# A change to a kernel

A Trainium2 kernel in Tile for eight cores. Each change is traced through the code before it is run; then its result is given, and at the end why.

## The inputs

From the reference program:

~~~python
D_MODEL = 1024
BATCH = 1
SEQ = 1024
DEPTH = 2
GRID_W = 64
HEAD_DIM = D_MODEL // 16
GROUP_W = 4 * HEAD_DIM
MIX_WIDTH = 4 * GROUP_W
N_HEADS_A = 4
N_KV_A = 2
GQA_GROUP = N_HEADS_A // N_KV_A
N_HEADS_B = 4
MLA_Q_RANK = 3 * HEAD_DIM
MLA_KV_RANK = 2 * HEAD_DIM
MLA_NOPE = HEAD_DIM
MLA_ROPE = HEAD_DIM // 2
MLA_V = HEAD_DIM
N_HEADS_C = 4
DIFF_QK = HEAD_DIM // 2
DIFF_V = HEAD_DIM
N_HEADS_D = 4
NA_ROWS_MAX = 8
NA_COLS = 16
D_FF = 4 * D_MODEL
Q_BLOCK = 128
ROPE_BASE = 10000.0
EPS = 1e-6
A_COLS = (N_HEADS_A + 2 * N_KV_A) * HEAD_DIM
B_COLS = MLA_Q_RANK + MLA_KV_RANK + MLA_ROPE
C_COLS = 3 * GROUP_W
D_COLS = 3 * GROUP_W
IN_COLS = A_COLS + B_COLS + C_COLS + D_COLS
SPLITS = (A_COLS, A_COLS + B_COLS, A_COLS + B_COLS + C_COLS)
kernel_name = 'hybrid_parallel_heads_encoder'
_drawn_inputs = setup_float32
def setup_float32(seed: int = 0) -> dict:
    key = jax.random.key(0)
    ks = jax.random.split(key, 26)
    L = DEPTH
    def dense(k, fan_in, fan_out):
        return jax.random.normal(k, (L, fan_in, fan_out), jnp.float32) * fan_in ** -0.5
    def gain(k, dim):
        return 1.0 + 0.02 * jax.random.normal(k, (L, dim), jnp.float32)
    def small(k, shape, sc):
        return sc * jax.random.normal(k, shape, jnp.float32)
    return {
        'x': jax.random.normal(ks[0], (BATCH, SEQ, D_MODEL), jnp.float32),
        'norm_mix_pre': gain(ks[1], D_MODEL),
        'norm_mix_post': gain(ks[2], D_MODEL),
        'norm_mlp_pre': gain(ks[3], D_MODEL),
        'norm_mlp_post': gain(ks[4], D_MODEL),
        'w_in': dense(ks[5], D_MODEL, IN_COLS),
        'a_q_norm': gain(ks[6], HEAD_DIM),
        'a_k_norm': gain(ks[7], HEAD_DIM),
        'b_cq_norm': gain(ks[8], MLA_Q_RANK),
        'b_ckv_norm': gain(ks[9], MLA_KV_RANK),
        'b_w_uq': dense(ks[10], MLA_Q_RANK, N_HEADS_B * (MLA_NOPE + MLA_ROPE)),
        'b_w_ukv': dense(ks[11], MLA_KV_RANK, N_HEADS_B * (MLA_NOPE + MLA_V)),
        'c_lambda_q1': small(ks[12], (L, DIFF_QK), 0.1),
        'c_lambda_k1': small(ks[13], (L, DIFF_QK), 0.1),
        'c_lambda_q2': small(ks[14], (L, DIFF_QK), 0.1),
        'c_lambda_k2': small(ks[15], (L, DIFF_QK), 0.1),
        'd_rel_bias': small(ks[16], (L, N_HEADS_D, 2 * NA_ROWS_MAX - 1, 2 * NA_COLS - 1), 0.1),
        'g_out_a': gain(ks[17], GROUP_W),
        'g_out_b': gain(ks[18], GROUP_W),
        'g_out_c': gain(ks[19], DIFF_V),
        'g_out_d': gain(ks[20], GROUP_W),
        'w_out': dense(ks[21], MIX_WIDTH, D_MODEL),
        'w_up': dense(ks[22], D_MODEL, D_FF),
        'w_down': dense(ks[23], D_FF, D_MODEL),
    }
def setup_float32(seed=0):
    import zlib
    import numpy as np
    out = dict(_drawn_inputs(seed))
    spreads = {}
    factors = {'norm_mix_post': 2.98,
     'norm_mlp_pre': 3.546,
     'norm_mlp_post': 3.646,
     'a_q_norm': 7.639,
     'a_k_norm': 7.103,
     'b_cq_norm': 8.0,
     'b_ckv_norm': 3.879,
     'c_lambda_q2': 3.657,
     'c_lambda_k2': 2.975,
     'g_out_a': 5.992,
     'g_out_b': 6.314,
     'g_out_c': 8.0,
     'g_out_d': 6.119}
    for name, (base, spread) in spreads.items():
        noise = np.random.default_rng([zlib.crc32(name.encode()), seed]).standard_normal(out[name].shape)
        drawn = base * np.exp(spread * noise) if base else spread * noise
        out[name] = __import__('jax').numpy.asarray(drawn.astype(out[name].dtype))
    for name, factor in factors.items():
        out[name] = (out[name] * factor).astype(out[name].dtype)
    return out
def setup_inputs():
    return {k: jnp.asarray(v).astype(jnp.bfloat16) for k, v in setup_float32(0).items()}
~~~

## The kernel

This version passes the check below. Parts that the changes do not touch are left out, as marked.

~~~python
import math
from contextlib import ExitStack
import numpy as np
import ml_dtypes
import concourse.bass as bass
from concourse import mybir
from concourse.libnrt import PhysicalAddress, get_dma_mask_from_physical, logical_to_physical_core_id
dt = mybir.dt
AF = mybir.ActivationFunctionType
AL = mybir.AluOpType
AX = mybir.AxisListType.X
BF = dt.bfloat16
HF = dt.float16
F32 = dt.float32
L = 2
EPS = 1e-6
NEG = -30000.0
NARM = 256
FLOOR = 1.0e-25
LIMIT = 1536
PVLAG = 2
def phys(logical, parity):
    return logical_to_physical_core_id(logical, parity, trn_type="TRN2")
ALL8 = [list(range(8))]
def input_shard_spec():
    return {
        "x": (None, ("core_a", "core_b", "hbm"), None),
        "w_up": (None, None, ("core_b", "hbm")),
        "w_down": (None, ("core_b", "hbm"), None),
    }
def _tables():
    b16 = ml_dtypes.bfloat16
    t = np.arange(1024)
    inv = 10000.0 ** (-np.arange(0, 32, 2, dtype=np.float32) / 32)
    inv = inv.astype(np.float32)
    def cs(pos):
        a = pos.astype(np.float32)[:, None] * inv[None, :]
        return np.cos(a).astype(np.float32), np.sin(a).astype(np.float32)
    cr, sr = cs(t // 64)
    cc, sc = cs(t % 64)
# ... lines 41 to 71 left out
    for p in range(8):
        sb = min(max(p - 2, 0), 3)
        for qr in range(128):
# ... lines 75 to 80 left out
            m[lo:lo + 8, c0:c0 + 16] = 0.0
    return dict(rope=rope, aq=aq.reshape(32, 512).astype(np.float16), ak=akx.reshape(256, 4096).astype(np.float16),
                sq=sq.astype(np.float16), mask=mask.reshape(1024, 640).astype(b16),
                zero=np.zeros((136, 128), b16))
def kernel(tc, ins, outs):
    nc = tc.nc
    tb = {k: nc.inline_tensor(v, name="tbl_" + k) for k, v in _tables().items()}
    with ExitStack() as es:
        cp = es.enter_context(tc.tile_pool(name="const", bufs=1))
        wp = es.enter_context(tc.tile_pool(name="wts", bufs=12))
        gp = es.enter_context(tc.tile_pool(name="gat", bufs=1))
        ap_ = es.enter_context(tc.tile_pool(name="act", bufs=1))
        sp = es.enter_context(tc.tile_pool(name="small", bufs=2))
        pp = es.enter_context(tc.tile_pool(name="psum", bufs=1, space=bass.MemoryType.PSUM))
        dp = es.enter_context(tc.tile_pool(name="dram", bufs=1, space=bass.MemoryType.DRAM))
        _body(tc, nc, ins, outs, tb, cp, wp, gp, ap_, sp, pp, dp)
def _body(tc, nc, ins, outs, tb, cp, wp, gp, ap_, sp, pp, dp):
    P = 128
    pid = nc.sync.partition_id()
    pidg = nc.gpsimd.partition_id()
    sbg = nc.gpsimd.snap((0x33321000 >> (pidg * 4)) & 3, min_val=0, max_val=3)
    zrow = nc.sync.snap(((0x01222234 >> (pid * 4)) & 7) * 2, min_val=0, max_val=8)
    def SP(shape, dtype, name):
        big = math.prod(shape[1:]) * (4 if dtype == F32 else 2) >= 768
        return sp.tile(shape, dtype, name=name, tag={"tC0": "axn", "tC1": "at1", "oc": "at2", "ocsq": "asq"}.get(name, name), bufs=1 if big else 2)
    shared_ps = {}
    PS = lambda tag, name: shared_ps[tag] if tag in shared_ps else pp.tile([P, 512], F32, tag=tag, bufs={"S": 3, "T": 3, "V": 2}[tag], name=name)
    nc.scalar.preload_act_table_set("natural_log_exp_and_others")
    x = ap_.tile([P, 1024], F32, name="xres")
    xb = ap_.tile([P, 1024], BF, tag="yt", bufs=2, name="xb")
    nc.sync.dma_start(out=xb[:], in_=ins["x"][0])
    R1 = cp.tile([16, 128], BF, name="R1")
    nc.scalar.dma_start(out=R1[:], in_=ins["norm_mix_pre"].rearrange("l (k p) -> (l k) p", p=P))
    idt = cp.tile([P, 128], HF, name="idt")
    nc.scalar.dma_start(out=idt[:], in_=tb["sq"][:, 0:128])
    sqt = cp.tile([P, 640], HF, name="sqt")
    ident, J, bdiag = idt[:], sqt[:, 0:128], sqt[:, 128:640]
    R1b = cp.tile([6, 128], BF, name="R1b")
    nc.vector.memset(R1b[:], 0.0)
    G1 = cp.tile([P, 32], F32, name="G1")
    G1b = cp.tile([P, 8], F32, name="G1b")
    G2 = cp.tile([P, 32], F32, name="G2")
    epst = cp.tile([P, 1], F32, name="epst")
    nc.vector.memset(epst[:], EPS)
    last = []
    def after(ins_, dep):
        tc.add_manual_dep(ins_.ins, dep.ins.name, mybir.DependencyInfo(mybir.DependencyClass.Sync, mybir.DependencyReason.DATA), reason="order")
    def wdma(out, in_, dep=None):
        ins_ = nc.sync.dma_start(out=out, in_=in_)
        if dep is not None:
            after(ins_, dep)
        if len(last) >= 3:
            tc.add_manual_dep(ins_.ins, last[-3].ins.name,
                              mybir.DependencyInfo(mybir.DependencyClass.Sync, mybir.DependencyReason.DATA),
                              reason="throttle")
        last.append(ins_)
    def load_win(l, lo, hi, dep=None):
        w = hi - lo
        t = wp.tile([P, 8, w], BF, tag="w", name="w_in_c")
        wdma(t[:], ins["w_in"][l].rearrange("(k p) n -> p k n", p=P)[:, :, lo:hi], dep)
        return t
    def load_win_all(l, between=None, part=None, c=None, dep=None):
        c = {} if c is None else c
        for nm, lo, hi in (("ck", 1120, 1376), ("cv", 1376, 1632), ("b", 512, 864), ("akv", 256, 512),
                           ("cq", 864, 1120), ("dk", 1888, 2144), ("dv", 2144, 2400),
                           ("aq", 0, 256), ("dq", 1632, 1888))[slice(None) if part is None else part]:
            if nm == "b":
                c[nm] = []
                for kh in range(2):
                    t = wp.tile([P, 4, 352], BF, tag="w", name="w_in_c")
                    wdma(t[:], ins["w_in"][l].rearrange("(k p) n -> p k n", p=P)[:, 4 * kh:4 * kh + 4, lo:hi])
                    c[nm].append(t)
            else:
                c[nm] = load_win(l, lo, hi, dep)
# ... lines 155 to 158 left out
    W = [dict(), dict()]
    def pb(nme, n):
        a_ = ins[nme][0:1, 0:1]
        return bass.AP(a_.tensor, a_.offset, [[0, P], [n, L], [1, n]])
    rope = cp.tile([P, 256], F32, name="rope")
    wuq = cp.tile([P, L, 2, 384], BF, name="wuq")
    wukv = cp.tile([P, L, 512], BF, name="wukv")
    gag = cp.tile([P, L, 2, 64], BF, name="gag")
    lamv = cp.tile([P, L, 4, 32], BF, name="lamv")
    mask = cp.tile([P, 640], BF, name="mask")
    R2 = cp.tile([32, 128], BF, name="R2")
    nc.vector.memset(R2[:], 0.0)
    gpost = cp.tile([P, L, 2, 1024], BF, name="gpost")
    hin = [gp.tile([P, 8, 128], HF, name="hin%d" % i) for i in range(3)]
    pin = [gp.tile([P, 1024], HF, name="pin%d" % i) for i in range(3)]
    id16 = cp.tile([P, 128], HF, name="id16")
    nc.scalar.mul(id16[:], ident, 16.0)
    KA = gp.tile([P, 8, 2, 128], HF, name="KA")
    KB = gp.tile([P, 8, 4, 128], HF, name="KB")
    KC = gp.tile([P, 8, 4, 128], HF, name="KC")
    KD = gp.tile([64, 8, 4, 128], HF, name="KD")
    KDw = gp.tile([P, 5, 4, 128], HF, name="KDw")
    VA = gp.tile([P, 8, 130], HF, name="VA")
    VB = gp.tile([P, 8, 262], HF, name="VB")
    VC = gp.tile([P, 8, 262], HF, name="VC")
    VD = gp.tile([P, 8, 260], HF, name="VD")
    VDw = gp.tile([P, 5, 260], HF, name="VDw")
    KAo = gp.tile([64, 2, 128], HF, name="KAo")
    KBo = gp.tile([96, 4, 128], HF, name="KBo")
    KCo = gp.tile([P, 4, 128], HF, name="KCo")
    KDo = gp.tile([64, 4, 128], HF, name="KDo")
    VAo = gp.tile([P, 2, 65], HF, name="VAo")
    VBx = gp.tile([P, 262], HF, name="VBx")
    VBo = VBx[:, 0:260].rearrange("p (h d) -> p h d", d=65)
    VCx = gp.tile([P, 262], HF, name="VCx")
    VCo = VCx[:, 0:260].rearrange("p (h d) -> p h d", d=65)
    VDo = gp.tile([P, 4, 65], HF, name="VDo")
    for t in (VAo, VBx, VCx, VDo):
        nc.gpsimd.memset(t[:], 1.0)
    sel = cp.tile([P, 4], BF, name="sel")
# ... lines 199 to 201 left out
    sel2 = cp.tile([P, 2], BF, name="sel2")
# ... lines 203 to 205 left out
    relb = cp.tile([60, L, 31], BF, name="relb")
    ones1 = cp.tile([P, 1], BF, name="ones1")
    nc.vector.memset(ones1[:], 1.0)
    onesr = cp.tile([1, P], BF, name="onesr")
    nc.vector.memset(onesr[:], 1.0)
    nc.vector.memset(KCo[:], 0.0)
    QA = gp.tile([P, 4, 128], HF, name="QA")
    QB = gp.tile([P, 4, 128], HF, name="QB")
    QC = gp.tile([P, 4, 2, 128], HF, name="QC")
    QD = gp.tile([P, 4, 128], HF, name="QD")
# ... lines 216 to 221 left out
    nmX = {"A": cp.tile([P, 4, 65], HF, name="nmXA"), "D": cp.tile([P, 4, 65], HF, name="nmXD"),
           "B": cp.tile([P, 4, 97], HF, name="nmXB"), "C0": cp.tile([P, 2, 97], HF, name="nmXC0"),
           "C1": cp.tile([P, 2, 97], HF, name="nmXC1")}
    for t in nmX.values():
        nc.gpsimd.memset(t[:], 0.0)
    Z = [dp.tile([4, 34, 128], BF, name="Z%d" % l) for l in range(L)]
    Bq = [cp.tile([P, 4, 640], BF, name="Bq%d" % l) for l in range(L)]
    def bias_zero(l):
        nc.sync.dma_start(out=Z[l][:].rearrange("h r (a c) -> (h r a) c", c=128), in_=tb["zero"][:, :])
    def bias_table(l):
        nc.sync.dma_start(out=Z[l][:, 2:17, 48:79], in_=ins["d_rel_bias"][l])
    def load_bias(l):
        for h in range(4):
            for b in range(2):
                base = Z[l][h, bass.ds(zrow + b, 10), 0:64]
                src = bass.AP(base.tensor, base.offset, [[1, 64], [128, 10], [1, 64]])
                nc.sync.dma_start(out=Bq[l][64 * b:64 * b + 64, h].rearrange("p (t k) -> p t k", k=64), in_=src)
# ... lines 239 to 276 left out
    x16 = ap_.tile([P, 1024], HF, tag="xn", bufs=1, name="x16")
    nc.gpsimd.tensor_copy(x16[:], xb[:])
    tabA = cp.tile([P, L, 2, 2, 64], F32, name="tabA")
    def make_tabA(l):
        for i in (1, 0):
            g = gag[:, l, i]
            sc_ = 0.125 if i == 0 else 1.0
            nc.gpsimd.tensor_tensor(tabA[:, l, i, 0], rope[:, 0:64], g, AL.mult)
            gv = g.rearrange("p (a b c) -> p a b c", a=2, b=2)
            rv = rope[:, 64:128].rearrange("p (a b c) -> p a b c", a=2, b=2)
            ov = tabA[:, l, i, 1].rearrange("p (a b c) -> p a b c", a=2, b=2)
            for b in range(2):
                nc.gpsimd.tensor_tensor(ov[:, :, b], rv[:, :, b], gv[:, :, 1 - b], AL.mult)
            if i == 0:
                nc.gpsimd.tensor_scalar(tabA[:, l, i], tabA[:, l, i], sc_, None, AL.mult)
    lam = cp.tile([P, L], F32, name="lam")
    def make_lam(l):
        pr = SP([P, 2, 32], F32, name="pr")
        lv = lamv[:, l].rearrange("p (a b) d -> p a b d", b=2)
        nc.vector.tensor_mul(pr[:], lv[:, :, 0], lv[:, :, 1])
        s2 = SP([P, 2], F32, name="s2")
        nc.vector.reduce_sum(s2[:], pr[:], axis=AX)
        e2 = SP([P, 2], F32, name="e2")
        nc.scalar.activation(e2[:], s2[:], AF.Exp)
        li = 0.8 - 0.6 * math.exp(-0.3 * l)
        nc.vector.scalar_tensor_tensor(lam[:, l:l + 1], e2[:, 0:1], li, e2[:, 1:2], AL.add, AL.subtract)
    def cols(R, G, n):
        pt = PS("T", "cols")
        nc.tensor.matmul(pt[:, 0:n], lhsT=R[:], rhs=ident[0:n, 0:n], start=True, stop=True)
        nc.vector.tensor_copy(G[:, 0:n], pt[:, 0:n])
    cols(R1, G1, 16)
    def out_gains():
        cols(R2, G2, 32)
        for i in range(L):
            li = 0.8 - 0.6 * math.exp(-0.3 * i)
            nc.vector.tensor_scalar(G2[:, 28 + i:29 + i], G2[:, 28 + i:29 + i], 1.0 - li, None, AL.mult)
    def gather(l, key):
        return {"A": G2[:, 16 + 2 * l:18 + 2 * l], "B": G2[:, 20 + 2 * l:22 + 2 * l],
                "D": G2[:, 24 + 2 * l:26 + 2 * l], "C": G2[:, 28 + l:29 + l]}[key]
    def rstd(ms, n):
        t = sp.tile([P, 8], F32, name="rt", bufs=4)
        nc.scalar.activation(t[:, 0:n], ms, AF.Ln, bias=epst[:, 0:1])
        r = sp.tile([P, 8], F32, name="rr", bufs=4)
        nc.scalar.activation(r[:, 0:n], t[:, 0:n], AF.Exp, scale=-0.5)
        return r
    def ln_exp(src, bias=0.0, scale=1.0):
        t = sp.tile([P, 8], F32, name="rt", bufs=4)
        nc.scalar.activation(t[:, 0:1], src, AF.Ln, bias=bias, scale=scale)
        r = sp.tile([P, 8], F32, name="rr", bufs=4)
        nc.scalar.activation(r[:, 0:1], t[:, 0:1], AF.Exp, scale=-0.5)
        return r[:, 0:1]
    def diag(*r):
        d_ = sp.tile([P, 128], HF, name="dg", tag="dg", bufs=3)
        nc.vector.tensor_scalar(d_[:], ident, r[0], r[1] if len(r) > 1 else None, AL.mult, *([AL.mult] if len(r) > 1 else []))
        return d_
    def to_hT(srcs, gain):
        hT = ap_.tile([P, 8, 128], HF, tag="hT", bufs=2, name="hT")
# ... lines 334 to 346 left out
    ms = cp.tile([P, 1], F32, name="ms")
    def first_norm():
        sq_ = ap_.tile([P, 1024], BF, tag="po", bufs=2, name="sqx")
        ss = SP([P, 1], F32, name="ssx")
        nc.scalar.activation(sq_[:], xb[:], AF.Square, scale=1.0 / 32, accum_out=ss[:])
        nc.gpsimd.tensor_scalar(ms[:], ss[:], EPS, None, AL.add)
        return to_hT([(xb, diag(ln_exp(ss[:], epst[:, 0:1])))], G1[:, 0:8])
    def scale_y(ys, g, late=None):
        ss = SP([P, 3], F32, name="ssy")
        t = ap_.tile([P, 1024], BF, tag="yt", bufs=2, name="t")
# ... lines 357 to 371 left out
    def add_norm(ys, g, gain, late=None):
        t, r = scale_y(ys, g, late)
        bc = SP([P, 3], F32, name="bc")
        jk = [ap_.tile([P, 1024], BF, tag="po", bufs=2, name="jk") for _ in range(2)]
# ... lines 376 to 381 left out
        dt_ = sp.tile([P, 128], HF, name="dg", tag="dg", bufs=3)
# ... lines 383 to 390 left out
        return hT
    def warm(n, pin=False):
        ps = PS("T", "warm")
        for _ in range(n):
            i_ = nc.tensor.matmul(ps[:], lhsT=ident, rhs=sqt[:, 128:640], start=True, stop=True, skip_group_check=True)
            if pin:
                tc.keep_in_program_order(i_)
    junk = ap_.tile([P, 512], BF, name="junk")
    junkv = ap_.tile([P, 256], BF, name="junkv")
    def transpose2(src, gain, dst, ks, d=None):
        ps = PS("T", "tp")
        for i, k in enumerate(ks):
            nc.tensor.matmul(ps[:, 128 * i:128 * i + 128], lhsT=src[:, 128 * k:128 * k + 128], rhs=ident if d is None else d, start=True, stop=True)
        n = len(ks)
        nc.vector.tensor_tensor(dst[:, ks[0]:ks[0] + n], ps[:, 0:128 * n].rearrange("p (k f) -> p k f", f=128),
                                gain.rearrange("p (k o) -> p k o", o=1).to_broadcast([P, n, 128]), AL.mult)
    for l in range(L):
        with tc.collective(replica_groups=ALL8, shared_outs=[KA[0:64], KB[0:96], KC[0:32], KC[64:96], KD[:], VA[:], VB[:], VC[:], VD[:]], sems=9) as cc:
# ... lines 409 to 416 left out
            def bcast(key, out, in_):
                s = sems.pop(0)
                pat = "R p h f -> S p R h f" if len(in_.shape) == 3 else "R p f -> S p R f"
                inc = cc.remote_dma_broadcast_einops(out, in_, remote_sem=s, repeat=pat)
                waits.setdefault(key, []).append((s, inc, out))
            def arrive(key):
                for s, inc, o in waits[key]:
                    cc.wait_inc(s, inc, acquire=[o])
            def projT(w, ncol):
                ps = PS("S", "pT")
                for j in range(ncol // 128):
                    for k in range(8):
                        nc.tensor.matmul(ps[:, 128 * j:128 * j + 128], lhsT=w[:, k, 128 * j:128 * j + 128], rhs=hT[:, k], start=(k == 0), stop=(k == 7))
                return ps
            def proj(w, ncol, tag):
                ps = PS(tag, "pj")
                for k in range(8):
                    rhs = w[k // 4][:, k % 4, 0:ncol] if isinstance(w, list) else w[:, k, 0:ncol]
                    nc.tensor.matmul(ps[:, 0:ncol], lhsT=hT[:, k], rhs=rhs, start=(k == 0), stop=(k == 7))
                return ps
            def vcopy(vo, ps, lo, n):
                return nc.scalar.copy(vo[:, :, 0:64], ps[:, lo:lo + 64 * n].rearrange("p (h d) -> p h d", d=64))
            def c_scatter(dst, ps, scale):
                for g in range(4):
                    m = g % 2
                    o = dst[64 * m:64 * m + 32].rearrange("p (j g) f -> p j g f", g=2)[:, :, g // 2]
                    i = ps[32 * g:32 * g + 32, 0:256].rearrange("p (j f) -> p j f", f=128)
                    nc.scalar.mul(o, i, scale)
            def d_scatter(dst, ps, scale):
                for g in range(2):
                    o = dst[0:64].rearrange("p (j g) f -> p j g f", g=2)[:, :, g]
                    i = ps[64 * g:64 * g + 64, 0:256].rearrange("p (j f) -> p j f", f=128)
                    if g % 2 == 0:
                        nc.scalar.mul(o, i, scale)
                    else:
                        nc.vector.tensor_scalar(o, i, scale, None, AL.mult)
            def cq_scatter(ps, scale):
                for g in range(4):
                    m = g % 2
                    o = QC[64 * m:64 * m + 32, :, m].rearrange("p (j g) f -> p j g f", g=2)[:, :, g // 2]
                    i = ps[32 * g:32 * g + 32, 0:256].rearrange("p (j f) -> p j f", f=128)
                    nc.scalar.mul(o, i, scale)
# ... lines 459 to 480 left out
            osb = ap_.tile([P, 1024], HF, tag="osb", bufs=1, name="osb")
            mT = ap_.tile([P, 8, 128], HF, tag="mT", bufs=1, name="mT")
            ys = []
            def mm(o, a, b, start):
                nc.tensor.matmul(o, lhsT=a, rhs=b, start=start, stop=True, skip_group_check=True)
            class GroupC:
                key = "C"
                def __init__(self, g, fast):
                    self.g, self.fast = g, fast
                def fin(self):
                    pvv = self.pvb[:, 0:260].rearrange("p (h m d) -> p h m d", h=2, m=2)
                    rs = SP([P, 2, 2], F32, name="rsC")
                    if self.fast:
                        nc.vector.tensor_scalar(good[:, 4 * self.g:4 * self.g + 4], self.pvb[:, 64:260:65], FLOOR, None, AL.is_ge)
                    nc.vector.tensor_scalar(rs[:], pvv[:, :, :, 64], 1.0e-30, None, AL.max)
                    nc.vector.reciprocal(rs[:], rs[:])
                    nc.vector.tensor_scalar(rs[:, :, 1], rs[:, :, 1], lam[:, l:l + 1], None, AL.mult)
                    t_ = SP([P, 2, 2, 64], F32, name="tC0")
                    nc.vector.tensor_tensor(t_[:], pvv[:, :, :, 0:64], rs[:].rearrange("p h (m o) -> p h m o", o=1).to_broadcast([P, 2, 2, 64]), AL.mult)
                    oc = SP([P, 2, 64], F32, name="ocC")
                    nc.gpsimd.tensor_tensor(oc[:], t_[:, :, 0], t_[:, :, 1], AL.subtract)
                    self.oc = oc
                def fin2(self):
                    oc = self.oc
                    ss = SP([P, 2], F32, name="ssC")
                    for h in range(2):
                        nc.vector.scalar_tensor_tensor(junkv[:, 0:64], oc[:, h], 1.0 / 64, oc[:, h], AL.mult, AL.mult, accum_out=ss[:, h:h + 1])
                    r = rstd(ss[:], 2)
                    o = osb[:, 512 + 128 * self.g:640 + 128 * self.g].rearrange("p (h d) -> p h d", d=64)
                    nc.vector.tensor_tensor(o, oc[:], r[:, 0:2].rearrange("p (h o) -> p h o", o=1).to_broadcast([P, 2, 64]), AL.mult)
                def finT(self):
                    transpose2(osb, gather(l, "C"), mT, [4 + self.g])
            class GroupH:
                def __init__(self, key, off, fast=False):
                    self.key, self.off, self.fast, self.d = key, off, fast, None
                def fin(self):
                    pvv = self.pvb[:, 0:260].rearrange("p (h d) -> p h d", d=65)
                    rs = SP([P, 4], F32, name="rsF")
                    if self.key == "D":
                        if self.fast:
                            nc.vector.tensor_scalar(good[:, 8:12], pvv[:, :, 64], FLOOR, None, AL.is_ge)
                        nc.vector.tensor_scalar(rs[:], pvv[:, :, 64], 1.0e-30, None, AL.max)
                        nc.vector.reciprocal(rs[:], rs[:])
                    else:
                        nc.vector.reciprocal(rs[:], pvv[:, :, 64])
                    o = osb[:, self.off:self.off + 256]
                    nc.vector.tensor_tensor(o.rearrange("p (h d) -> p h d", d=64), pvv[:, :, 0:64], rs[:].rearrange("p (h o) -> p h o", o=1).to_broadcast([P, 4, 64]), AL.mult)
                    self.o = o
                def fin2(self):
                    o = self.o
                    ss = SP([P, 1], F32, name="ssF")
                    nc.vector.scalar_tensor_tensor(junkv[:, 0:256], o, 1.0 / 256, o, AL.mult, AL.mult, accum_out=ss[:])
                    self.r = rstd(ss[:], 1)[:, 0:1]
                    self.d = None if self.key == "A" else diag(self.r)
                def finT(self):
                    k = self.off // 128
                    transpose2(osb, gather(l, self.key), mT, [k, k + 1], self.d and self.d[:])
            def c_own(g, ps):
                bd = bdiag[:, 256 * g:256 * g + 256].rearrange("p (h o f) -> p h o f", h=2, o=1)
                mm(ps[:].rearrange("p (h m f) -> p h m f", h=2, m=2), ident, bd.to_broadcast([P, 2, 2, 128]), True)
            def parts_C(g, fast):
                grp, out = GroupC(g, fast), []
                mx = SP([P, 2, 2, 3], F32, name="mxC")
                nmt = nmX["C%d" % g]
                def S_own(ps):
                    c_own(g, ps)
                    for i in range(4):
                        mm(ps[:, 128 * i:128 * i + 128], QC[:, 2 * g + i // 2, i % 2], KCo[:, 2 * g + i // 2], False)
                    nc.vector.tensor_reduce(mx[:, :, :, 0:1], ps[:].rearrange("p (h m f) -> p h m f", h=2, m=2), AX, AL.max)
                def T_own(st):
                    c_own(g, st)
                    for h in range(2):
                        mm(st[:, 256 * h:256 * h + 256], KCo[:, 2 * g + h], QC[:, 2 * g + h], False)
                for h in range(2):
                    hh = 2 * g + h
                    def S(ps, m, c, h=h, hh=hh):
                        mm(ps[:], QC[:, hh, m], KC[:, 4 * c:4 * c + 4, hh], True)
                        nc.vector.reduce_max(mx[:, h, m, 1 + c:2 + c], ps[:], axis=AX)
                    def nm(h=h):
                        nc.vector.tensor_reduce(nmt[:, h, 32:97:64], mx[:, h], AX, AL.max, negate=True)
                    def nmT(h=h, hh=hh):
                        pt = PS("T", "nmT")
                        mm(pt[0:97, 0:128], nmt[:, h], ident, True)
                        nc.scalar.copy(QC[32:33, hh, 0], pt[32:33, 0:128])
                        nc.vector.tensor_copy(QC[96:97, hh, 1], pt[96:97, 0:128])
                    def T(st, kp, hh=hh):
                        for j in range(2):
                            mm(st[:, 256 * j:256 * j + 256], KC[:, 2 * kp + j, hh], QC[:, hh], True)
                    Ss = [lambda ps, m=m, c=c, S=S: S(ps, m, c) for m in range(2) for c in range(2)]
                    Ts = [(lambda st, kp=kp, T=T: T(st, kp),
                           [(2 * h + i % 2, VC[:, 2 * kp + i // 2, 65 * hh:65 * hh + 65]) for i in range(4)]) for kp in range(4)]
                    if h == 0:
                        Ss = [S_own] + Ss
                    else:
                        Ts.append((T_own, [(i, VCo[:, 2 * g + i // 2]) for i in range(4)]))
                    out.append(dict(grp=grp, S=Ss, T=Ts, nm=nm, nmT=nmT, first=None, last=h == 1, start=h == 0))
                return out
            def parts_AB(key, K, Vt, Q, row, hk, off):
                grp, out = GroupH(key, off), []
                nmt = nmX[key]
                for half_ in range(2):
                    h0 = 2 * half_
                    mx = SP([P, 2, 2], F32, name="mxA")
                    def S(ps, h, c, h0=h0, mx=mx):
                        mm(ps[:], Q[:, h0 + h], K[:, 4 * c:4 * c + 4, (h0 + h) // hk], True)
                        nc.vector.reduce_max(mx[:, h, c:c + 1], ps[:], axis=AX)
                    def nm(h0=h0, mx=mx):
                        nc.vector.tensor_reduce(nmt[:, h0:h0 + 2, row:row + 1], mx[:], AX, AL.max, negate=True)
                    def nmT(h0=h0):
                        pt = PS("T", "nmT")
                        for i in range(2):
                            mm(pt[0:row + 1, 128 * i:128 * i + 128], nmt[:, h0 + i], ident, True)
                        nc.scalar.copy(Q[row:row + 1, h0:h0 + 2], pt[row:row + 1, 0:256].rearrange("p (h f) -> p h f", h=2))
                    def T(st, kp, h0=h0):
                        for j in range(2):
                            for h in range(0, 2, hk):
                                mm(st[:, 256 * j + 128 * h:256 * j + 128 * (h + hk)], K[:, 2 * kp + j, (h0 + h) // hk], Q[:, h0 + h:h0 + h + hk], True)
                    Ss = [lambda ps, h=h, c=c, S=S: S(ps, h, c) for h in range(2) for c in range(2)]
                    Ts = []
                    for kp in range(4):
                        V = []
                        for i in range(4):
                            hv = (h0 + i % 2) // hk
                            V.append((h0 + i % 2, Vt[:, 2 * kp + i // 2, 65 * hv:65 * hv + 65]))
                        Ts.append((lambda st, kp=kp, T=T: T(st, kp), V))
                    out.append(dict(grp=grp, S=Ss, T=Ts, nm=nm, nmT=nmT, first=(lambda: arrive(key)) if half_ == 0 else None, last=half_ == 1, start=half_ == 0))
                return out
            def part_D(fast):
                mx = SP([P, 4, 5], F32, name="mxD")
                def first():
                    arrive("D")
                    nc.gpsimd.dma_start(out=KDw[0:64], in_=KD[:, bass.ds(sbg, 5)])
                    nc.gpsimd.dma_start(out=VDw[:], in_=VD[:, bass.ds(sbg, 5)])
                def S(ps, u):
                    mm(ps[:].rearrange("p (h f) -> p h f", h=4), J, Bq[l][:, :, 128 * u:128 * u + 128], True)
                    for h in range(4):
                        mm(ps[:, 128 * h:128 * h + 128], QD[:, h], KDw[:, u, h], False)
                    nc.vector.tensor_reduce(mx[:, :, u:u + 1], ps[:].rearrange("p (h f) -> p h f", h=4), AX, AL.max)
                def nm():
                    nc.vector.tensor_reduce(nmX["D"][:, :, 64:65], mx[:], AX, AL.max, negate=True)
                def nmT():
                    pt = PS("T", "nmT")
                    for i in range(4):
                        mm(pt[0:65, 128 * i:128 * i + 128], nmX["D"][:, i], ident, True)
                    nc.vector.tensor_copy(QD[64:65].rearrange("p h f -> p (h f)"), pt[64:65, :])
                def T(st, u):
                    for h in range(4):
                        mm(st[:, 128 * h:128 * h + 128], Bq[l][:, h, 128 * u:128 * u + 128], J, h == 0)
                        mm(st[:, 128 * h:128 * h + 128], KDw[:, u, h], QD[:, h], False)
                return [dict(grp=GroupH("D", 768, fast), S=[lambda ps, u=u: S(ps, u) for u in range(5)],
                             T=[(lambda st, u=u: T(st, u), [(i, VDw[:, u, 65 * i:65 * i + 65]) for i in range(4)]) for u in range(5)],
                             nm=nm, nmT=nmT, first=first, last=True, start=True)]
            def w_out(ys, ks):
                for n in range(2):
                    for k in ks:
                        mm(ys[n][:], mT[:, k], wout[k // 2][:, k % 2, 512 * n:512 * n + 512], k in (0, 4))
            late = []
            def unit(p, u, fast):
                st = PS("T", "st")
                PT = ap_.tile([P, 4, 128], BF if fast else HF, tag="PT", bufs=4, name="PT")
                p["T"][u][0](st)
                nc.scalar.activation(PT[:].rearrange("p h f -> p (h f)"), st[:], AF.Exp, bias=negs[p["grp"].key == "D"][:, 0:1] if fast else 0.0)
                return PT
            def pv_unit(p, u, PT):
                g = p["grp"]
                if u == 0 and p["start"]:
                    g.pvb = PS("V", "pv")
                for i, (col, V) in enumerate(p["T"][u][1]):
                    mm(g.pvb[:, 65 * col:65 * col + 65], PT[:, i], V, u == 0 and p["start"] and i == 0)
            good = SP([P, 12], BF, name="good")
            flag = SP([1, 1], dt.int32, name="flag")
            def set_flag():
                gs = PS("T", "gs")
                mm(gs[0:1, 0:12], ones1[:], good[:], True)
                fl = SP([1, 1], F32, name="flf")
                nc.vector.reduce_sum(fl[:], gs[0:1, 0:12], axis=AX)
                nc.vector.tensor_copy(flag[:], fl[:])
            def attention():
                pC = parts_C(0, True) + parts_C(1, True)
                pB = parts_AB("B", KB, VB, QB, 96, 1, 256)
                pA = parts_AB("A", KA, VA, QA, 64, 2, 0)
                pD = part_D(True)
                Tu = [(p, u) for p in pC + pB + pD + pA for u in range(len(p["T"]))]
                N = len(Tu)
                extra, PTs = {}, {}
                at = lambda k, f: extra.setdefault(k, []).append(f)
                slots = iter(list(range(8, 16)) + [17, 19, 21, 23, 25, 26, 27, 28])
                for p in pB + pA:
                    if p["first"]:
                        at(6 if p in pB else 10, p["first"])
                    for S in p["S"]:
                        k = next(slots)
                        at(k, lambda S=S: S(PS("S", "s")))
                    at(k, p["nm"])
                    at(k + 3, p["nmT"])
                at(7, pD[0]["first"])
                at(13, lambda: qd_norm(kqs[1][:, 1:2], 64.0 / 256))
                at(15, lambda: bound(1, VB, 1.03 * 16, True))
                at(21, lambda: spread(1))
                at(37, set_flag)
                if l == 0:
                    at(10, out_gains)
                for k in range(N + PVLAG):
                    if k < N:
                        p, u = Tu[k]
                        PTs[k] = unit(p, u, p in pC)
                    j = k - PVLAG
                    if j >= 0:
                        p, u = Tu[j]
                        pv_unit(p, u, PTs.pop(j))
                        if p["last"] and u == len(p["T"]) - 1:
                            g = p["grp"]
                            g.fin()
                            if g.key != "A":
                                at(k + 2, g.fin2)
                                at(k + (5 if g.key == "D" else 8), g.finT)
                    for f in extra.pop(k, []):
                        f()
                    if k == N - 3:
                        ys.extend(PS("S", "y") for _ in range(2))
                        w_out(ys, (4, 5))
                    yield
                assert not extra
                w_out(ys, (2, 3))
                g.finT()
                g.fin2()
                w_out(ys, (6, 7))
                ev = [ap_.tile([P, 512], F32, tag="po", bufs=2, name="ev") for _ in range(2)]
                yd = [PS("T", "yd") for _ in range(2)]
                late.extend([yd, ev, g.r])
                save_y()
                w_out(yd, (0, 1))
            def save_y():
                for i in range(2):
                    nc.scalar.copy(late[1][i][:], ys[i][:])
            def true_max():
                one = {t: PS(t, "one") for t in "ST"}
                shared_ps.update(one)
                for p in parts_C(0, False) + parts_C(1, False) + part_D(False):
                    for S in p["S"]:
                        S(PS("S", "s"))
                    p["nm"]()
                    p["nmT"]()
                    for u in range(len(p["T"])):
                        pv_unit(p, u, unit(p, u, False))
                    if p["last"]:
                        p["grp"].fin()
                        p["grp"].fin2()
                        p["grp"].finT()
                for ks in ((4, 5), (2, 3), (6, 7)):
                    w_out(ys, ks)
                save_y()
                shared_ps.clear()
                nc.vector.memset(QD[64:65], 0.0)
                nc.vector.memset(QC[32:33, :, 0], 0.0)
                nc.vector.memset(QC[96:97, :, 1], 0.0)
            order_stack = ExitStack()
            order_stack.enter_context(tc.manual_schedule(engines={mybir.EngineType.PE}))
            att, last_kv, wout = None, None, []
            def step(n=1):
                for _ in range(n):
                    next(att)
            def norms(ps, scale, name, sl=sel, n=4):
                sq_ = ap_.tile([P, 8, 128], BF, tag="po", bufs=2, name=name)
                nc.scalar.activation(sq_[:, 0:2].rearrange("p j f -> p (j f)"), ps[:, 0:256], AF.Square, scale=scale)
                def rest(out, mul):
                    kn = PS("T", "kn")
                    for j in range(2):
                        nc.tensor.matmul(kn[:, n * j:n * j + n], lhsT=sq_[:, j], rhs=sl[:], start=True, stop=True)
                    k2 = SP([P, 1], F32, name="k2")
                    nc.vector.reduce_max(k2[:], kn[:, 0:2 * n], axis=AX)
                    nc.vector.tensor_scalar(out, k2[:], mul, None, AL.mult)
                return rest
            ps = projT(win["ck"], 256)
            c_scatter(KCo, ps, 1.0)
# ... lines 756 to 805 left out
            nc.tensor.matmul(pr_[64:96, 0:128], lhsT=krb[:], rhs=ident, start=True, stop=True)
            nc.scalar.copy(KBo[0:64].rearrange("p h f -> p (h f)"), pk[0:64, :])
            nc.vector.tensor_copy(KBo[64:96], pr_[64:96, 0:128].rearrange("p (o f) -> p o f", o=1).to_broadcast([32, 4, 128]))
            bcast("B", KB[0:96], KBo[:])
# ... lines 810 to 816 left out
            for h in range(2):
                nc.tensor.matmul(pt[0:64, 128 * h:128 * h + 128], lhsT=ko[:, h], rhs=ident, start=True, stop=True)
            nc.scalar.copy(KAo[:].rearrange("p h f -> p (h f)"), pt[0:64, 0:256])
            bcast("A", KA[0:64], KAo[:])
            kqs = [SP([P, 3], BF, name="kq%d" % i) for i in range(2)]
# ... lines 822 to 824 left out
            def bound(w, V, c, rel):
                kq, n = kqs[w], 3 if rel else 2
                nc.vector.reduce_max(kq[:, 0:1], V[:, :, 260], axis=AX)
                if rel:
                    nc.vector.memset(kq[:, 2:3], NEG)
                    nc.vector.reduce_max(kq[0:60, 2:3], relb[:, l], axis=AX)
                pt = PS("T", "kqT")
                for i in range(n):
                    nc.tensor.matmul(pt[0:1, 128 * i:128 * i + 128], lhsT=kq[:, i:i + 1], rhs=ident, start=True, stop=True)
                kq1 = SP([1, 3], F32, name="kq1")
                nc.vector.reduce_max(kq1[:, 0:n], pt[0:1, 0:128 * n].rearrange("p (a f) -> p a f", f=128), axis=AX)
                k_ = SP([1, 1], F32, name="kq2a")
                if rel:
                    nc.vector.tensor_scalar(k_[:], kq1[:, 0:1], -c, kq1[:, 2:3], AL.mult, AL.subtract)
                else:
                    nc.vector.tensor_scalar(k_[:], kq1[:, 0:1], -c, None, AL.mult)
                nc.vector.scalar_tensor_tensor(kq2[w][:], kq1[:, 1:2], -c, k_[:], AL.mult, AL.add)
            def spread(w):
                pt = PS("T", "kqb")
                nc.tensor.matmul(pt[:, 0:1], lhsT=onesr[:], rhs=kq2[w][:], start=True, stop=True)
                nc.vector.tensor_copy(negs[w][:], pt[:, 0:1])
            arrive("C")
            bound(0, VC, 1.03 * 128 * 32.0 ** -0.5, False)
            ps = proj(win["aq"], 256, "V")
            qa = a_rope(ps, 4, 0, "q")
# ... lines 850 to 860 left out
            ps = projT(win["dq"], 256)
            d_scatter(QD, ps, 0.125)
            qd_norm = norms(ps, 0.125, "qsq", sel2, 2)
            pq = PS("T", "pqb")
            nc.tensor.matmul(pq[:, 0:384], lhsT=cqT[:, 0], rhs=wuq[:, l, 0], start=True, stop=False)
            nc.tensor.matmul(pq[:, 0:384], lhsT=cqT[0:64, 1], rhs=wuq[0:64, l, 1], start=False, stop=True)
            qo = SP([P, 4, 96], HF, name="qo")
            pqv = pq[:, 0:384].rearrange("p (h d) -> p h d", d=96)
            nc.scalar.mul(qo[:, :, 0:64], pqv[:, :, 0:64], 96.0 ** -0.5)
            q1 = SP([P, 4, 32], F32, name="q1")
            q2 = SP([P, 4, 32], F32, name="q2")
            bcr = lambda t, n: t.rearrange("p (o d) -> p o d", o=1).to_broadcast([P, 4, n])
            nc.vector.tensor_mul(q1[:], pqv[:, :, 64:96], bcr(rope[:, 128:160], 32))
            nc.vector.tensor_mul(q2[:, :, 0:16], pqv[:, :, 80:96], bcr(rope[:, 160:176], 16))
# ... lines 875 to 878 left out
            for h in range(4):
                nc.tensor.matmul(pt[0:64, 128 * h:128 * h + 128], lhsT=qa[:, h], rhs=ident, start=True, stop=True)
            nc.scalar.copy(QA[0:64].rearrange("p h f -> p (h f)"), pt[0:64, :])
            step(1)
            pt = PS("T", "qbT")
            for h in range(4):
                nc.tensor.matmul(pt[0:96, 128 * h:128 * h + 128], lhsT=qo[:, h], rhs=ident, start=True, stop=True)
            nc.scalar.copy(QB[0:96].rearrange("p h f -> p (h f)"), pt[0:96, :])
            if l == 0:
                nc.gpsimd.memset(KB[96:128], 1.0)
                nc.gpsimd.memset(KA[64:128], 1.0)
                nc.gpsimd.memset(KDw[64:128], 1.0)
            for i in range(4):
                t = wp.tile([P, 2, 1024], BF, tag="w", name="w_out_c")
                wdma(t[:], ins["w_out"][l].rearrange("(k p) n -> p k n", p=P)[:, 2 * i:2 * i + 2], last_kv if i == 0 else None)
                wout.append(t)
            up, dn = [], []
            for c in range(4):
                t = wp.tile([P, 8, 256], BF, tag="w", name="w_up_c")
                wdma(t[:], ins["w_up"][l].rearrange("(k p) n -> p k n", p=P)[:, :, 256 * c:256 * c + 256])
                up.append(t)
            for c in range(4):
                t = wp.tile([P, 2, 1024], BF, tag="w", name="w_dn_c")
                wdma(t[:], ins["w_down"][l].rearrange("(k p) n -> p k n", p=P)[:, 2 * c:2 * c + 2])
                dn.append(t)
            if l == 0:
                nc.sync.dma_start(out=gpost[:, :, 0], in_=pb("norm_mix_post", 1024))
                nc.sync.dma_start(out=gpost[:, :, 1], in_=pb("norm_mlp_post", 1024))
                bias_zero(1)
                bias_table(1)
                load_bias(1)
            for h in range(4):
                nc.gpsimd.tensor_tensor(Bq[l][:, h], Bq[l][:, h], mask[:], AL.add)
            for _ in att:
                pass
            fv = nc.values_load(flag[:], min_val=0, max_val=1536)
            order_stack.close()
        with tc.If(fv < LIMIT, preferred_fallthrough_block=False):
            true_max()
        warm(14, True)
        last_layer = l == L - 1
        XO = [KC[:].rearrange("p r h f -> p r (h f)").bitcast(BF), KB[:].rearrange("p r h f -> p r (h f)").bitcast(BF)]
        so = [t[:] for t in hin + pin] + ([KC[:], KB[:]] if last_layer else [])
        with tc.collective(replica_groups=ALL8, shared_outs=so, sems=8 if last_layer else 6, alternate_barrier_sems=True) as cc:
            hs, psm = cc.sems[0:3], cc.sems[3:6]
            hT = add_norm(ys, gpost[:, l, 0], G2[:, 8 * l:8 * l + 8], late)
            def send(items):
                for arm in tc.SwitchCoreId([mybir.EngineType.Pool], n=NARM):
                    base = arm.logical - arm.logical % 8
                    for peer, o, i, sem in items(arm.logical % 8):
                        ps_, pd_ = (phys(base + r, arm.node_id_4 & 1) for r in (arm.logical % 8, peer))
                        to = PhysicalAddress.from_phys(pd_)
                        cc.remote_dma(o, i, remote_sem=sem, pid=to.pnc, routing_id=to.rid, dma_engine_mask=get_dma_mask_from_physical(ps_, pd_))
            send(lambda r: [(r ^ s_, hin[s_ - 1][:], hT[:], hs[s_ - 1]) for s_ in (1, 2, 3)])
            if not last_layer:
                W[l + 1]["in"] = load_win_all(l + 1, part=slice(0, 3))
            fT = ap_.tile([P, 8, 4, 128], BF, tag="fT", bufs=1, name="fT")
            for s_ in range(4):
# ... lines 937 to 939 left out
                for g in range(2):
# ... lines 941 to 945 left out
                    rl = ap_.tile([P, 4, 128], HF, tag="rl", bufs=2, name="rl")
                    nc.scalar.activation(rl[:].rearrange("p j f -> p (j f)"), ps[:], AF.Relu)
                    nc.vector.tensor_mul(fT[:, 4 * g:4 * g + 4, s_], rl[:], rl[:])
            for s_ in (1, 2, 3, 0):
                ys = [PS("ST"[s_ % 2], "y") for _ in range(2)]
                for n in range(2):
                    for k in range(8):
                        nc.tensor.matmul(ys[n][:], lhsT=fT[:, k, s_], rhs=dn[k // 2][:, k % 2, 512 * n:512 * n + 512], start=(k == 0), stop=(k == 7 and s_ > 0), skip_group_check=True)
                    if s_:
                        if n == 0:
                            po = ap_.tile([P, 1024], HF, tag="po", bufs=2, name="po")
                            nc.scalar.mul(po[:, 0:512], ys[0][:], 1.0 / 16)
                        else:
                            last_po = nc.vector.tensor_scalar(po[:, 512:1024], ys[1][:], 1.0 / 16, None, AL.mult)
                            send(lambda r: [(r ^ s_, pin[s_ - 1][:], po[:], psm[s_ - 1])])
            for n in range(2):
                for t in (1, 2, 3):
                    if n == 0:
                        cc.wait_inc(psm[t - 1], 16, acquire=[pin[t - 1][:]])
                    nc.tensor.matmul(ys[n][:], lhsT=id16[:], rhs=pin[t - 1][:, 512 * n:512 * n + 512], start=False, stop=(t == 3), skip_group_check=True)
            if not last_layer:
                load_win_all(l + 1, part=slice(3, None), c=W[l + 1]["in"], dep=last_po)
                warm(12, True)
                pending = (ys, gpost[:, l, 1])
            if last_layer:
                ov = outs[0][0].rearrange("(r p) f -> p r f", p=P)
                xo = ap_.tile([P, 1024], BF, tag="xn", bufs=1, name="xo")
                t, r = scale_y(ys, gpost[:, l, 1])
                for i in range(2):
                    h = slice(512 * i, 512 * i + 512)
                    last_x = nc.vector.scalar_tensor_tensor(xo[:, h], t[:, h], r, x[:, h], AL.mult, AL.add)
                XV = XO
                for arm in tc.SwitchCoreId([mybir.EngineType.Pool], n=NARM):
                    rank = arm.logical % 8
                    at = [phys(arm.logical - rank + r, arm.node_id_4 & 1) for r in range(8)]
                    mask_ = get_dma_mask_from_physical(at[rank], at[0])
                    to = PhysicalAddress.from_phys(at[0])
                    for i in range(2):
                        cc.remote_dma(XV[i][:, rank], xo[:, 512 * i:512 * i + 512], remote_sem=cc.sems[6 + i], pid=to.pnc, routing_id=to.rid, dma_engine_mask=mask_)
                    if rank == 0:
                        for i in range(2):
                            inc = sum(bin(get_dma_mask_from_physical(a_, at[0])).count("1") for a_ in at)
                            cc.wait_inc(cc.sems[6 + i], inc, acquire=[XO[i]])
                for i in range(2):
# ... lines 990 to 992 left out
~~~

## The check

Each version is built for the chip and then run in the instruction-level simulator with its race detector on. The run must end, and the outputs must be finite and agree with the reference within bounds. A version can fail by a data race, a semaphore race, a deadlock, NaN or inf, wrong values, a read of memory that it has not written, or a refusal by the build. The simulator fills memory that was never written with NaN and refuses most reads of bytes that still belong to an earlier tile. Tile gives a tile its slot at its first write; tiles of one tag take their slots in the order in which the code first writes them, while other ready work may be reordered; a deadlock over slots is found when the kernel is built.

## Change 1, to the kernel above

~~~diff
--- before.py
+++ after.py
@@ -17,7 +17,7 @@
 NEG = -30000.0
 NARM = 256
 FLOOR = 1.0e-25
-LIMIT = 1536
+FORCE = 0
 PVLAG = 2
 def phys(logical, parity):
     return logical_to_physical_core_id(logical, parity, trn_type="TRN2")
@@ -635,9 +635,11 @@
                     for k in ks:
                         mm(ys[n][:], mT[:, k], wout[k // 2][:, k % 2, 512 * n:512 * n + 512], k in (0, 4))
             late = []
-            def unit(p, u, fast):
+            def PTt(fast):
+                return ap_.tile([P, 4, 128], BF if fast else HF, tag="PT", bufs=4, name="PT")
+            def unit(p, u, fast, PT=None):
                 st = PS("T", "st")
-                PT = ap_.tile([P, 4, 128], BF if fast else HF, tag="PT", bufs=4, name="PT")
+                PT = PT or PTt(fast)
                 p["T"][u][0](st)
                 nc.scalar.activation(PT[:].rearrange("p h f -> p (h f)"), st[:], AF.Exp, bias=negs[p["grp"].key == "D"][:, 0:1] if fast else 0.0)
                 return PT
@@ -648,13 +650,40 @@
                 for i, (col, V) in enumerate(p["T"][u][1]):
                     mm(g.pvb[:, 65 * col:65 * col + 65], PT[:, i], V, u == 0 and p["start"] and i == 0)
             good = SP([P, 12], BF, name="good")
-            flag = SP([1, 1], dt.int32, name="flag")
-            def set_flag():
+            flags = [SP([1, 1], dt.int32, name="flag%d" % i) for i in range(2)]
+            span = [(0, 8), (8, 12)]
+            def set_flag(w):
+                a, b = span[w]
                 gs = PS("T", "gs")
-                mm(gs[0:1, 0:12], ones1[:], good[:], True)
+                mm(gs[0:1, 0:b - a], ones1[:], good[:, a:b], True)
                 fl = SP([1, 1], F32, name="flf")
-                nc.vector.reduce_sum(fl[:], gs[0:1, 0:12], axis=AX)
-                nc.vector.tensor_copy(flag[:], fl[:])
+                nc.vector.reduce_sum(fl[:], gs[0:1, 0:b - a], axis=AX)
+                nc.vector.tensor_copy(flags[w][:], fl[:])
+            fvs = {}
+            def load_flag(w):
+                fvs[w] = nc.values_load(flags[w][:], min_val=0, max_val=128 * (span[w][1] - span[w][0]))
+            def redo(w, parts):
+                with tc.If(fvs[w] < 128 * (span[w][1] - span[w][0]) + FORCE, preferred_fallthrough_block=False):
+                    one = {t: PS(t, "one") for t in "STV"}
+                    shared_ps.update(one)
+                    PT = PTt(False)
+                    for p in parts(False):
+                        for S in p["S"]:
+                            S(PS("S", "s"))
+                        p["nm"]()
+                        p["nmT"]()
+                        for u in range(len(p["T"])):
+                            pv_unit(p, u, unit(p, u, False, PT))
+                        if p["last"]:
+                            p["grp"].fin()
+                            p["grp"].fin2()
+                            p["grp"].finT()
+                    shared_ps.clear()
+                    if w:
+                        nc.vector.memset(QD[64:65], 0.0)
+                    else:
+                        nc.vector.memset(QC[32:33, :, 0], 0.0)
+                        nc.vector.memset(QC[96:97, :, 1], 0.0)
             def attention():
                 pC = parts_C(0, True) + parts_C(1, True)
                 pB = parts_AB("B", KB, VB, QB, 96, 1, 256)
@@ -677,7 +706,11 @@
                 at(13, lambda: qd_norm(kqs[1][:, 1:2], 64.0 / 256))
                 at(15, lambda: bound(1, VB, 1.03 * 16, True))
                 at(21, lambda: spread(1))
-                at(37, set_flag)
+                at(23, lambda: set_flag(0))
+                at(27, lambda: load_flag(0))
+                at(33, lambda: redo(0, lambda fast: parts_C(0, fast) + parts_C(1, fast)))
+                at(35, lambda: set_flag(1))
+                at(38, lambda: load_flag(1))
                 if l == 0:
                     at(10, out_gains)
                 for k in range(N + PVLAG):
@@ -704,36 +737,14 @@
                 w_out(ys, (2, 3))
                 g.finT()
                 g.fin2()
+                redo(1, part_D)
                 w_out(ys, (6, 7))
                 ev = [ap_.tile([P, 512], F32, tag="po", bufs=2, name="ev") for _ in range(2)]
                 yd = [PS("T", "yd") for _ in range(2)]
+                for i in range(2):
+                    nc.scalar.copy(ev[i][:], ys[i][:])
+                w_out(yd, (0, 1))
                 late.extend([yd, ev, g.r])
-                save_y()
-                w_out(yd, (0, 1))
-            def save_y():
-                for i in range(2):
-                    nc.scalar.copy(late[1][i][:], ys[i][:])
-            def true_max():
-                one = {t: PS(t, "one") for t in "ST"}
-                shared_ps.update(one)
-                for p in parts_C(0, False) + parts_C(1, False) + part_D(False):
-                    for S in p["S"]:
-                        S(PS("S", "s"))
-                    p["nm"]()
-                    p["nmT"]()
-                    for u in range(len(p["T"])):
-                        pv_unit(p, u, unit(p, u, False))
-                    if p["last"]:
-                        p["grp"].fin()
-                        p["grp"].fin2()
-                        p["grp"].finT()
-                for ks in ((4, 5), (2, 3), (6, 7)):
-                    w_out(ys, ks)
-                save_y()
-                shared_ps.clear()
-                nc.vector.memset(QD[64:65], 0.0)
-                nc.vector.memset(QC[32:33, :, 0], 0.0)
-                nc.vector.memset(QC[96:97, :, 1], 0.0)
             order_stack = ExitStack()
             order_stack.enter_context(tc.manual_schedule(engines={mybir.EngineType.PE}))
             att, last_kv, wout = None, None, []
@@ -911,10 +922,7 @@
                 nc.gpsimd.tensor_tensor(Bq[l][:, h], Bq[l][:, h], mask[:], AL.add)
             for _ in att:
                 pass
-            fv = nc.values_load(flag[:], min_val=0, max_val=1536)
             order_stack.close()
-        with tc.If(fv < LIMIT, preferred_fallthrough_block=False):
-            true_max()
         warm(14, True)
         last_layer = l == L - 1
         XO = [KC[:].rearrange("p r h f -> p r (h f)").bitcast(BF), KB[:].rearrange("p r h f -> p r (h f)").bitcast(BF)]
~~~

### Trace

**Step 1. The hunks in order.**
- Constants: `LIMIT = 1536` goes, `FORCE = 0` comes.
- `PTt`, `unit(..., PT=None)`: tag `PT`, 4 slots; a caller may hand in a tile.
- `flags`, `span`, `set_flag(w)`, `load_flag(w)`, `redo(w, parts)`: two int32 flags, PSUM tags S, T, V, one PT tile, a `tc.If`, memsets of `QC` or `QD` rows.
- Schedule: `at(23)`, `at(27)`, `at(33)`, `at(35)`, `at(38)` replace `at(37, set_flag)`.
- Tail: `redo(1, part_D)` before `w_out(ys, (6, 7))`; `save_y` written inline; `true_max` removed.
- The single `values_load` and the late `tc.If` are removed.

**Step 2. Unit numbering.** `parts_C(0)` has 4 + 5 = 9 units (0–8) and `parts_C(1)` nine (9–17). `pB` has 8 (18–25), `pD` 5 (26–30), `pA` 8 (31–38). So N = 39 and k runs 0 to 40. The pv of unit j runs at k = j + 2. The `fin` calls fall at k = 10 (C0), 19 (C1), 27 (B), 32 (D) and 40 (A). C finT falls at 18 and 27. B has fin2 at 29 and finT at 35; D has fin2 at 34 and finT at 37. Every new `at` key is below 41 and ahead of its turn, so `assert not extra` holds.

**Step 3. Are the flags complete when read?** C0 writes `good[:, 0:4]` at k = 10 and C1 writes `good[:, 4:8]` at 19; `set_flag(0)` at 23 multiplies `good[:, 0:8]`. D writes `good[:, 8:12]` at 32; `set_flag(1)` is at 35. Sums are at most 128·8 = 1024 and 128·4 = 512, matching `max_val` and the If thresholds with FORCE 0. The old 1536 equals 1024 + 512. The operands are `ones1` [128,1] bf16 and `good` bf16, with a [1, b−a] result. Each flag is written by `tensor_copy(flags[w][:], fl[:])` before `load_flag(w)`, at 27 and 38. Closed by those lines.

**Step 4. PSUM at k = 33.** `unit` and `pv_unit` run before the extras, so A has just taken its V tile with unit 31. V tiles are first written in the order C0, C1, B, D, A, then `one`. With two slots, `one` needs D's slot, whose last reader is D's `fin` at k = 32, earlier in the code and not dependent on the If. A's open accumulation stays in the other slot. The Trainium skill's PSUM page says first_mm clears bits over the bank it writes only, so A's partial sum survives the redo's start=True. S: the last score tile is at slot 28, and `ys` starts at k = 36, so `one` takes a free slot. T: st 33 is drained by an Exp before the If, and no T tile spans it. No slot waits on code after the If.

**Step 5. PT slots at k = 33.** Live tiles are units 32 and 33, since 31 was popped at this k. The redo takes one tile for all its units, so three of four slots are in use. Inside, Exp writes PT, pv reads it, and the next Exp waits for that read through Tile's tracking. `PT = PT or PTt(fast)` depends on a tile being truthy; no printed line makes a tile falsy. The last redo pv frees the slot for unit 34.

**Step 6. Small tiles across the first If.** B's `dg` from k = 29 is read by finT at 35, across the If. `dg` has 3 slots and the C redo makes no diag. The redo takes `rsC`, `tC0` (tag `axn`, one slot), `ocC`, `ssC`, `rt` and `rr`. The earlier C `tC0` was last read at k = 19, and the `rt`/`rr` from B were consumed by `diag` at 29. `mxC` has two slots; the fast parts never run their C `S`, so their tiles are never first-written. Does a second group overwrite `oc` early? Each group runs fin, fin2, finT before the next group. Closed.

**Step 7. Values after the first redo.** It rewrites `osb[:, 512:768]` and `mT` 4 and 5. These are first consumed by `w_out(ys, (4, 5))` at k = 36, after the If in code order and with PE order held. `k in (0, 4)` starts the `ys` bank there. `gather(l, "C")` reads G2, filled at k = 10 in layer 0. `QC`, `KC`, `KCo`, `VC` and `lam` were all needed by the fast C units. The `QC` rows 32 and 96 are cleared at the end of the body, as the next layer's fast path requires, and C units are finished by then.

**Step 8. The second redo.** After the loop, A's `fin` has run, so its V slot is being released. `ys` holds two S slots and `one` gets the third. T is free once A's `finT` has been evacuated. PT is empty after unit 38's pv. `g` stays A's group, because `redo` has its own locals. A's `g.r` occupies one `rr` slot of four; D's redo adds one `rr` and one `dg`. `mT` 6 and 7 are rewritten before `w_out(ys, (6, 7))`, and KDw, VDw and `Bq[l]` are unchanged since the fast D. `w_out` then completes ks 4–7 and 2–3 exactly once. `ev` copies `ys` after that, and `yd` takes T slots freed by `one`. This replaces the recomputation of all six ks in `true_max`; no contribution is missing or doubled.

**Step 9. Does an earlier engine queue item depend on code after the If?** The If and the loads use every engine, SP included. Weight DMAs wait for slots of tag `w`: 12 slots, ten `w_in` tiles, then wout, up and dn, 12 more. All `w_in` readers are projections issued before `for _ in att`. Steps issued among the projections cannot reach k = 8, since B's scores need `QB`. So nothing queued ahead needs the redo or later code. `arrive` calls end at k = 10, before either If, so the remote data is already acquired. No cycle shows.

**Step 10. Removed waits and names.** The old If stood after the collective; its reads of `KC` and `VC` now lie inside. `LIMIT`, `fv`, `flag`, `save_y` and `true_max` have no remaining printed use. `shared_ps.clear()` runs before any further PS call, with no yield inside `redo`.

**Step 11. An If inside a collective and inside `manual_schedule` of the PE.** The If is scheduled as one unit, and PE program order agrees with that. `SwitchCoreId` already places branches inside a collective. The Trainium skill does not say whether the builder has a check against this nesting; no printed line shows one. Register values are read from `fvs[0]` in code following its load, and `sbg` already lives across an If between layers.

**Step 12. Weighing.** No certain fault was found. The riskiest new access is the V tile `one` beside A's open accumulation at k = 33; the two-slot tag with D's `fin` at k = 32 closes it. The remaining doubt is the nesting of step 11. The forecast is that the version passes.

Verdict before the run: it passes the check (chance of passing: 73 in 100).

### Result

The version passed the check.

## Why change 1 passed

A near version deadlocked:

~~~text
concourse.bass_interp.DeadlockException: Deadlock detected!
Tile pv_1230 (needed by I-1203, BassTileConditionalBlock from kernel.py::666) is waiting for a slot of tag 'V' of pool 'psum' (bufs=2); only 1 of that tag's slots is held (by pv_1198), but this control-flow block can't start until as many are free as its body uses.
Tile w_in_c_2532 (needed by I-2533, InstDMACopy from kernel.py::129) is waiting for a slot of tag 'w' of pool 'wts' (bufs=12); all of that tag's slots are held by w_dn_c_698, w_dn_c_700, w_dn_c_702, w_dn_c_704, w_out_c_682, w_out_c_684, w_out_c_686, w_out_c_688, w_up_c_690, w_up_c_692, w_up_c_694, w_up_c_696.
[cut]
~~~

From that version to this one:

~~~diff
--- before.py
+++ after.py
@@ -665,5 +665,5 @@
             def redo(w, parts):
                 with tc.If(fvs[w] < 128 * (span[w][1] - span[w][0]) + FORCE, preferred_fallthrough_block=False):
-                    one = {t: PS(t, "one") for t in "ST"}
+                    one = {t: PS(t, "one") for t in "STV"}
                     shared_ps.update(one)
                     PT = PTt(False)
~~~

The tightest place is tag `V`, with two slots, at the first `redo`. At k = 33 `pv_unit` has just opened A's accumulation with unit 31. That tile stays held until A's `fin` at k = 40, which lies after the If in the code. One slot remains, freed by D's `fin` at k = 32.

The rule comes from the near version's message, which gives it for tag `V`: this control-flow block cannot start "until as many are free as its body uses". `redo(0, ...)` runs two groups, C0 and C1, and each calls `g.pvb = PS("V", "pv")`. With `"ST"` each call makes a new tile, so the body uses two V slots while one is held by `pv_1198`, likely A's tile. The If waits for A to finish, and A's later units stand behind the If in the PE's fixed order. The `w_in_c_2532` line is likely a consequence: the loads wait for the weights of the stuck layer.

With `"STV"`, `PS` returns `shared_ps["V"]` for both groups. The body needs one V slot, and one is free. C0's `fin` drains the bank before C1's first matmul reopens it.

The earlier kernel also shared only `"ST"`, but its If came after `for _ in att`, when no group was open.

On a chip. No chip run of this version is shown, and a pass in the simulator leaves that open.

The trace in hindsight. The forecast was right. Step 4 decided it by counting one V tile against D's freed slot; it did not state that the block needs all its slots at entry, nor that two groups share that tile.

Step 5 is false in "frees the slot for unit 34": units 32, 33 and the redo use three of four slots, so one was already free. Step 8 is false in "T slots freed by `one`": `one` holds one of three T slots, and `yd` needs two. Step 9 is false in "already acquired": `wait_inc` only declares a count, and later accesses wait for it.

Step 9's limit on early steps rested partly on left-out lines. The pass settles that the builder accepts step 11's nesting and the truthiness of `PT`.

To carry over. When a conditional block moves to a point where an accumulation is still open, count the PSUM slots its whole body uses, over every group it runs, against those free at its entry, tag by tag.
